# A change to a kernel

A Trainium2 kernel in Tile. Each change is traced through the code before it is run; then its result is given, and at the end why.

## The inputs

From the reference program:

~~~python
D_MODEL = 2048
BATCH = 1
SEQ = 256
DEPTH = 2
MIX_WIDTH = D_MODEL
ATTN_WIDTH = MIX_WIDTH // 2
RWKV_WIDTH = MIX_WIDTH - ATTN_WIDTH
HEAD_DIM = 64
ATTN_HEADS = ATTN_WIDTH // HEAD_DIM
ATTN_KV_HEADS = 4
ATTN_GROUP = ATTN_HEADS // ATTN_KV_HEADS
KV_WIDTH = ATTN_KV_HEADS * HEAD_DIM
WINDOW = 128
ATTN_BLOCK = WINDOW
ROPE_THETA = 10000.0
RWKV_HEAD = 64
RWKV_HEADS = RWKV_WIDTH // RWKV_HEAD
DECAY_LORA = max(32, int(round(1.8 * RWKV_WIDTH ** 0.5 / 32)) * 32)
AAA_LORA = max(32, int(round(1.8 * RWKV_WIDTH ** 0.5 / 32)) * 32)
MV_LORA = max(32, int(round(1.3 * RWKV_WIDTH ** 0.5 / 32)) * 32)
GATE_LORA = max(32, int(round(0.6 * RWKV_WIDTH ** 0.8 / 32)) * 32)
RWKV_GN_EPS = 64e-5
FFN_HIDDEN = -(-8 * D_MODEL // (3 * 256)) * 256
LN_EPS = 1e-5
N_MOD = 6
DEEPNORM_ALPHA = (2.0 * DEPTH) ** 0.25
DEEPNORM_BETA = (8.0 * DEPTH) ** -0.25
ATTN_COLS = ATTN_WIDTH + 2 * KV_WIDTH
RWKV_COLS = 3 * RWKV_WIDTH + DECAY_LORA + AAA_LORA + GATE_LORA
~~~

The reference program's inputs, by name, type and shape:

~~~text
x: float32 [1, 256, 2048]
c: float32 [1, 2048]
positions: int32 [1, 256]
w_ada: float32 [2, 2048, 12288]
b_ada: float32 [2, 12288]
w_in: float32 [2, 2048, 4896]
attn_sinks: float32 [2, 16]
rwkv_mu: float32 [2, 3360]
rwkv_w0: float32 [2, 1024]
rwkv_w2: float32 [2, 64, 1024]
rwkv_a0: float32 [2, 1024]
rwkv_a2: float32 [2, 64, 1024]
rwkv_g2: float32 [2, 160, 1024]
rwkv_k_k: float32 [2, 1024]
rwkv_k_a: float32 [2, 1024]
rwkv_r_k: float32 [2, 16, 64]
rwkv_gn_w: float32 [2, 1024]
rwkv_gn_b: float32 [2, 1024]
rwkv_v0: float32 [1, 1024]
rwkv_v1: float32 [1, 1024, 32]
rwkv_v2: float32 [1, 32, 1024]
w_out: float32 [2, 2048, 2048]
ln1_w: float32 [2, 2048]
ln1_b: float32 [2, 2048]
w_gate_up: float32 [2, 2048, 11264]
w_down: float32 [2, 5632, 2048]
ln2_w: float32 [2, 2048]
ln2_b: float32 [2, 2048]
~~~

## The kernel

This version passes the check below. Parts that the changes do not touch are left out, as marked.

~~~python
import math
from contextlib import ExitStack
import concourse.bass as bass
import concourse.tile as tile
from concourse import mybir
from concourse.masks import make_identity
from concourse._compat import with_exitstack
F32 = mybir.dt.float32
F32R = mybir.dt.float32r
I32 = mybir.dt.int32
AF = mybir.ActivationFunctionType
ALU = mybir.AluOpType
AX = mybir.AxisListType
PSUM = bass.MemoryType.PSUM
DRAM = bass.MemoryType.DRAM
P = 128
D = 2048
T = 256
L = 2
KT = D // P
F = 5632
N_IN = 4896
AW = 1024
KVW = 256
RW = 1024
NPAIR = 8
CH = 64
NCH = T // CH
R0 = AW + 2 * KVW
LORA0 = R0 + 3 * RW
THETA = 10000.0
GN_EPS = 64e-5
LN_EPS = 1e-5
ALPHA = (2.0 * L) ** 0.25
DECAY = math.exp(-0.5)
NEG = -3.0e38
TWO_PI = 2.0 * math.pi
@with_exitstack
def hybrid_trunk_kernel(
    ctx: ExitStack,
    tc: tile.TileContext,
# ... lines 42 to 45 left out
):
    nc = tc.nc
    V, S, G, PE = nc.vector, nc.scalar, nc.gpsimd, nc.tensor
    dma = nc.sync.dma_start
    const = ctx.enter_context(tc.tile_pool(name="const", bufs=1))
    lhsp = ctx.enter_context(tc.tile_pool(name="lhsp", bufs=17))
    wp = ctx.enter_context(tc.tile_pool(name="wp", bufs=2))
    adap = ctx.enter_context(tc.tile_pool(name="adap", bufs=1))
    acc_ps = ctx.enter_context(tc.tile_pool(name="acc_ps", bufs=4, space=PSUM))
    ps = ctx.enter_context(tc.tile_pool(name="ps", bufs=4, space=PSUM))
    dram = ctx.enter_context(tc.tile_pool(name="dram", bufs=1, space=DRAM))
    def bank(name="mb"):
        return ps.tile([P, 512], F32, tag="mb", name=name)
    ident = const.tile([P, P], F32, name="ident")
    make_identity(nc, ident)
    bones = const.tile([P, P], F32, name="bones")
# ... lines 62 to 64 left out
    cent = const.tile([P, P], F32, name="cent")
    V.scalar_tensor_tensor(cent, bones, -1.0 / 64, ident, ALU.mult, ALU.add)
    rmask = const.tile([P, T], F32, name="rmask")
    V.memset(rmask, 1.0)
    V.memset(rmask.rearrange("p (c s) -> p c s", s=CH)[:, :, 0:1], 0.0)
    amask = const.tile([P, P], F32, name="amask")
    G.memset(amask, 1.0)
    for r0, c0, cmp in ((64, 0, ALU.is_gt), (0, 64, ALU.is_ge), (64, 64, ALU.is_ge)):
        blk = amask[r0:r0 + 64, c0:c0 + 64]
        G.affine_select(out=blk, in_=blk, pattern=[[1, 64]], compare_op=cmp, fill=0.0,
                        base=0, channel_multiplier=-1)
    G.memset(amask[0:64, 0:64], 0.0)
    wmask = const.tile([P, 2, P], F32, name="wmask")
    G.memset(wmask, 0.0)
    G.affine_select(out=wmask[:, 0, :], in_=wmask[:, 0, :], pattern=[[1, P]],
                    compare_op=ALU.is_gt, fill=NEG, base=0, channel_multiplier=-1)
    G.affine_select(out=wmask[:, 1, :], in_=wmask[:, 1, :], pattern=[[-1, P]],
                    compare_op=ALU.is_ge, fill=NEG, base=0, channel_multiplier=1)
    tinit = const.tile([P, 8, 32], F32, name="tinit")
# ... lines 84 to 86 left out
        G.affine_select(out=blk, in_=blk, pattern=[[-4, 8], [1, 32]], compare_op=ALU.is_equal,
                        fill=0.0, base=-q, channel_multiplier=0)
    mhalf = const.tile([P, 8], F32, name="mhalf")
    G.memset(mhalf, -0.5)
    PC = {}
    par = [const.tile([P, 2, P], F32, name=f"par{l}") for l in range(L)]
    DN = 27 + 8 * 6
    der = [const.tile([P, DN], F32, name=f"der{l}") for l in range(L)]
    mods = [const.tile([P, 6 * KT], F32, name=f"mods{l}") for l in range(L)]
    nsink = [const.tile([P, 16], F32, name=f"nsink{l}") for l in range(L)]
    with tc.tile_pool(name="setup", bufs=1) as sp:
        for l in range(L):
            prow = sp.tile([P, 2, P], F32, tag="prow", name=f"prow{l}")
# ... lines 100 to 122 left out
            V.tensor_copy(par[l].rearrange("p a b -> p (a b)"), pt[:, 0:2 * P])
    def prm(l, nm, i, n=1):
        o = PC[nm] + i
        return par[l][:, o // P, o % P:o % P + n]
    DO = {"omu": 0, "w0h": 27, "a0h": 35, "kah": 43, "okah": 51, "v0h": 59, "kkh": 67}
    def drv(l, nm, i, n=1):
        return der[l][:, DO[nm] + i:DO[nm] + i + n]
    for l in range(L):
# ... lines 131 to 139 left out
    cond = const.tile([P, KT], F32, name="cond")
    dma(cond, c.rearrange("b (p j) -> (b p) j", j=KT))
    S.activation(cond, cond, AF.Silu)
    cosk = const.tile([P, 2, 32], F32, name="cosk")
    sink_ = const.tile([P, 2, 32], F32, name="sink_")
    cosq = const.tile([P, 2, 32], F32, name="cosq")
    sinq = const.tile([P, 2, 32], F32, name="sinq")
    with tc.tile_pool(name="rope", bufs=1) as rp:
        import numpy as np
        inv = (np.float32(THETA) ** (-np.arange(0, 64, 2, dtype=np.float32) / np.float32(64))).astype(np.float32)
        invt = rp.tile([P, 32], F32, name="invt")
        for i in range(32):
            G.memset(invt[:, i:i + 1], float(inv[i]))
        posi = rp.tile([P, 2], I32, name="posi")
        dma(posi, positions.rearrange("b (t p) -> p (b t)", p=P), allow_slow_non_contiguous=True)
        posf = rp.tile([P, 2], F32, name="posf")
        V.tensor_copy(posf, posi)
        ang = rp.tile([P, 2, 32], F32, name="ang")
        for t in range(2):
            V.tensor_scalar_mul(ang[:, t, :], invt, posf[:, t:t + 1])
        kf = rp.tile([P, 2, 32], F32, name="kf")
# ... lines 161 to 166 left out
        for cc in (c1, c2, c3):
            V.scalar_tensor_tensor(ang, kf, -cc, ang, ALU.mult, ALU.add)
        lim = 3.1415925
        rc = rp.tile([P, 2, 32], F32, name="rc")
        V.tensor_scalar_add(rc, ang, math.pi / 2)
        wrap = rp.tile([P, 2, 32], F32, name="wrap")
# ... lines 173 to 180 left out
    def ada_steps(l, mod, half):
        src = w_ada[l].rearrange("(p j) n -> p j n", j=KT)
        n0 = mod * D + half * 1024
        acc = adap.tile([P, 1024], F32, tag="aacc", name="aacc")
        for j in range(KT):
            t = adap.tile([P, 1024], F32, tag="ast", name="ast", bufs=3)
            dma(t, src[:, j, n0:n0 + 1024])
            if j == 0:
                V.tensor_scalar_mul(acc, t, cond[:, 0:1])
            else:
                V.scalar_tensor_tensor(acc, t, cond[:, j:j + 1], acc, ALU.mult, ALU.add)
            yield
        col = mod * KT + half * 8
        for q in range(2):
            b = bank()
            for i in range(4):
                PE.transpose(b[:, i * P:(i + 1) * P], acc[:, (4 * q + i) * P:(4 * q + i + 1) * P], ident)
            V.reduce_sum(mods[l][:, col + 4 * q:col + 4 * q + 4], b.rearrange("p (i k) -> p i k", k=P), axis=AX.X)
        m = mods[l][:, col:col + 8]
        V.scalar_tensor_tensor(m, m, 1.0 if mod in (1, 4) else 0.0, prm(l, "b_ada", col, 8), ALU.add, ALU.add)
        yield
    def ada_all(units):
        for u in units:
            yield from ada_steps(*u)
    def halves(l, *ms):
        return [(l, m, h) for m in ms for h in (0, 1)]
    for _ in ada_all([(0, 1, 0), (0, 0, 0), (0, 1, 1), (0, 0, 1)]):
        pass
    ada_rest = ada_all(halves(0, 2, 4, 3, 5) + halves(1, 1, 0, 2, 4, 3, 5))
    def pump(n=1):
        for _ in range(n):
            next(ada_rest, None)
    def md(l, mod, kt, n=1):
        return mods[l][:, mod * KT + kt:mod * KT + kt + n]
    def split_lhs(name="lh"):
        return lhsp.tile([P, 2, T], F32R, tag="lhs", name=name)
    def make_u(pool, xt, scale, bias):
        us = []
        for k2 in range(KT // 2):
            b = bank().rearrange("p (k t) -> p k t", k=2)
            for i in range(2):
                for t in range(2):
                    PE.transpose(b[:, i, t * P:(t + 1) * P], xt[t][:, (2 * k2 + i) * P:(2 * k2 + i + 1) * P], ident)
            for i in range(2):
                kt = 2 * k2 + i
                uf = pool.tile([P, T], F32, tag="uf", name="uf", bufs=2)
                S.activation(uf, b[:, i, :], AF.Identity, bias=bias(kt), scale=scale(kt))
                u = split_lhs("u")
                V.tensor_copy(u[:, 0, :], uf)
                V.tensor_tensor(u[:, 1, :], uf, u[:, 0, :].bitcast(F32), ALU.subtract)
                us.append(u)
        return us
    def stream(srcs, W, kts, lhs, pieces, banks, first=True, last=True, pump_every=1):
        nk = max(1, 2048 // W)
        nk = 1 << (nk.bit_length() - 1)
        no = max(1, 1024 // W)
        n = len(kts)
        for i0 in range(0, n, nk):
            m = min(nk, n - i0)
            raw = wp.tile([P, 2048], F32, tag="raw", name="raw", bufs=3)
            rv = raw[:, 0:m * W].rearrange("p (k w) -> p k w", w=W)
            for dst, src in srcs(rv, kts[i0], m):
                dma(dst, src)
            for o0 in range(0, m, no):
                mo = min(no, m - o0)
                hi = wp.tile([P, 1024], F32R, tag="hi", name="hi", bufs=3)
                lo = wp.tile([P, 1024], F32R, tag="lo", name="lo", bufs=2)
                fl = raw[:, o0 * W:(o0 + mo) * W]
                S.copy(hi[:, 0:mo * W], fl)
                V.tensor_tensor(lo[:, 0:mo * W], fl, hi[:, 0:mo * W].bitcast(F32), ALU.subtract)
                for o in range(mo):
                    i = i0 + o0 + o
                    lt = lhs[i]
                    st, sp_ = first and i == 0, last and i == n - 1
                    for t in range(2):
                        xh, xl = lt[:, 0, t * P:(t + 1) * P], lt[:, 1, t * P:(t + 1) * P]
                        for q, (c0, w) in enumerate(pieces):
                            bt = banks[t][q][:, 0:w]
                            PE.matmul(bt, lhsT=xh, rhs=hi[:, o * W + c0:o * W + c0 + w], start=st, stop=False)
                            PE.matmul(bt, lhsT=xh, rhs=lo[:, o * W + c0:o * W + c0 + w], start=False, stop=False)
                        for q, (c0, w) in enumerate(pieces):
                            bt = banks[t][q][:, 0:w]
                            PE.matmul(bt, lhsT=xl, rhs=hi[:, o * W + c0:o * W + c0 + w], start=False, stop=sp_)
                pump(pump_every)
    def acc_banks(n):
        return [[acc_ps.tile([P, 512], F32, tag="acc", name="acc") for _ in range(n)] for _ in range(2)]
    def cols(w, c0, width):
        wv = w.rearrange("(k p) n -> p k n", p=P)
        def f(rv, k0, m):
            return [(rv, wv[:, k0:k0 + m, c0:c0 + width])]
        return f
    yd = dram.tile([L, NPAIR, P, T], F32, name="yd")
    vfirst = dram.tile([NPAIR, P, T], F32, name="vfirst")
    x1d = dram.tile([2, P, D], F32, name="x1d")
    def shift_mix(l, xs, src, ci, rows=P):
        S.activation(xs, src, AF.Copy, scale=drv(l, "omu", ci)[0:rows])
        V.scalar_tensor_tensor(xs[:, 1:T], src[:, 0:T - 1], prm(l, "mu", ci)[0:rows], xs[:, 1:T], ALU.mult, ALU.add)
    def split_y(y):
        yl = split_lhs("yl")
        S.copy(yl[:, 0, :], y)
        V.tensor_tensor(yl[:, 1, :], y, yl[:, 0, :].bitcast(F32), ALU.subtract)
        return yl
    def mixer(l, us, mixp, env):
        ys = [None] * KT
        pb = mixp
        pa_cm = tc.tile_pool(name=f"pre{l}", bufs=1, reuse_waits="tile")
        pa = pa_cm.__enter__()
        bk = acc_banks(1)
        stream(cols(w_in[l], LORA0, 288), 288, list(range(KT)), us, [(0, 288)], bk)
        stl = [pa.tile([P, 512], F32, tag="stg", name="stg", bufs=2) for _ in range(2)]
        for t in range(2):
            S.copy(stl[t][:, 0:288], bk[t][0][:, 0:288])
        xwa = pa.tile([P, T], F32, name="xwa")
        gda = pb.tile([P, T], F32, name="gda")
        gdb = pb.tile([32, T], F32, name="gdb")
        twd = pa.tile([P, T], F32, name="twd")
# ... lines 297 to 308 left out
        vx = pa.tile([P, NPAIR, CH + T], F32, name="vx")
# ... lines 310 to 312 left out
        for q in range(2):
            stv = [pa.tile([P, 512], F32, tag="stg", name="stg", bufs=2) for _ in range(2)]
# ... lines 315 to 327 left out
        if l > 0:
            v1t = pa.tile([P, NPAIR, 32], F32, name="v1t")
            dma(v1t, rwkv_v1[l - 1].rearrange("(q p) n -> p q n", p=P))
            hv = twd[64:96, :]
            b = bank()
            for p in range(NPAIR):
                PE.matmul(b[64:96, 0:T], lhsT=v1t[:, p, :], rhs=vx[:, p, CH:], start=(p == 0), stop=(p == NPAIR - 1))
            S.copy(hv, b[64:96, 0:T])
            for p2 in range(4):
                b = bank()
                v2t = pa.tile([P, T], F32, tag="w2a2", name="v2t", bufs=2)
                dma(v2t[64:96, :], rwkv_v2[l - 1, :, p2 * T:(p2 + 1) * T])
                for i in range(2):
                    p = 2 * p2 + i
                    PE.matmul(b[:, i * T:(i + 1) * T], lhsT=v2t[64:96, i * P:(i + 1) * P], rhs=hv, start=True, stop=True)
                for i in range(2):
                    p = 2 * p2 + i
                    gt = pa.tile([P, T], F32, tag="t_tha", name="gt", bufs=2)
                    S.activation(gt, b[:, i * T:(i + 1) * T], AF.Tanh, scale=0.5, bias=drv(l, "v0h", p))
                    vf = pa.tile([P, T], F32, tag="t_e2", name="vf", bufs=2)
                    dma(vf, vfirst[p])
                    V.tensor_sub(vf, vf, vx[:, p, CH:])
                    V.scalar_tensor_tensor(vf, gt, 1.0, vf, ALU.add, ALU.mult)
                    V.scalar_tensor_tensor(vx[:, p, CH:], vf, 0.5, vx[:, p, CH:], ALU.mult, ALU.add)
        wrk = w_in[l][:, R0:R0 + 2 * RW].rearrange("(k p) (s n) -> p k s n", p=P, s=2)
        deferred = []
        for g in range(4):
            gsl = slice(g * T, (g + 1) * T)
            w2a2 = pa.tile([P, T], F32, tag="w2a2", name="w2a2", bufs=2)
            dma(w2a2[0:64, :], rwkv_w2[l, :, gsl])
            dma(w2a2[64:128, :], rwkv_a2[l, :, gsl])
            g2a = pb.tile([P, T], F32, tag="g2a", name="g2a", bufs=2)
            dma(g2a, rwkv_g2[l, 0:P, gsl])
            g2b = pb.tile([32, T], F32, tag="g2b", name="g2b", bufs=1)
            dma(g2b, rwkv_g2[l, P:P + 32, gsl])
            bk = acc_banks(1)
            def rk_cols(rv, k0, m, g=g):
                return [(rv[:, :, s * 256:(s + 1) * 256], wrk[:, k0:k0 + m, s, g * 256:(g + 1) * 256]) for s in range(2)]
            stream(rk_cols, 512, list(range(KT)), us, [(0, 512)], bk)
            stg = [pa.tile([P, 512], F32, tag="stg", name="stg", bufs=2) for _ in range(2)]
            for t in range(2):
                S.copy(stg[t][:, 0:512], bk[t][0])
            zb, ab, ssb, bnb = bank("zb"), bank("ab"), None, None
            for i in range(2):
                p = 2 * g + i
                PE.matmul(zb[:, i * T:(i + 1) * T], lhsT=w2a2[0:64, i * P:(i + 1) * P], rhs=twd[0:64, :], start=True, stop=True)
            for i in range(2):
                p = 2 * g + i
                PE.matmul(ab[:, i * T:(i + 1) * T], lhsT=w2a2[64:128, i * P:(i + 1) * P], rhs=xwa[64:128, :],
                          start=True, stop=True)
            st = {}
            nscr = dram.tile([2, 2, NCH, 2, 32, 32], F32, tag="nscr", name="nscr", bufs=2)
            tscr = dram.tile([2, 2, NCH, 2, 32, 32], F32, tag="tscr", name="tscr", bufs=2)
            for i in range(2):
# ... lines 382 to 387 left out
                xr = pa.tile([P, T], F32, tag="t_xr", name="xr", bufs=2)
                xk = pa.tile([P, T], F32, tag="t_xk", name="xk", bufs=2)
                shift_mix(l, xk, tb[:, T:2 * T], 8 + p)
                shift_mix(l, xr, tb[:, 0:T], p)
                lw = pa.tile([P, T], F32, tag="t_s", name="lw", bufs=3)
                S.activation(lw, zb[:, i * T:(i + 1) * T], AF.Tanh, scale=0.5, bias=drv(l, "w0h", p))
                tha = pa.tile([P, T], F32, tag="t_tha", name="tha", bufs=2)
                S.activation(tha, ab[:, i * T:(i + 1) * T], AF.Tanh, scale=0.5, bias=drv(l, "a0h", p))
                V.tensor_scalar(lw, lw, -0.5 * DECAY, -0.5 * DECAY, ALU.mult, ALU.add)
                V.tensor_tensor_scan(lw, rmask, lw, 0.0, ALU.mult, ALU.add)
                lwv = lw.rearrange("p (c s) -> p c s", s=CH)
                e1 = pb.tile([P, NCH, CH + 1], F32, tag="e1", name="e1", bufs=3)
                V.memset(e1[:, :, 0:1], 1.0)
                S.activation(e1[:, :, 1:CH + 1], lwv, AF.Exp)
                e2 = pa.tile([P, T], F32, tag="t_e2", name="e2", bufs=2)
                S.activation(e2, lw, AF.Exp, scale=-1.0)
                e2v = e2.rearrange("p (c s) -> p c s", s=CH)
                kkn = pa.tile([P, T], F32, tag="t_kkn", name="kkn", bufs=2)
# ... lines 406 to 410 left out
                rs = pb.tile([64, NCH, 2], F32, tag="rs", name="rs", bufs=4)
                rsf = rs.rearrange("p c h -> p (c h)")
                V.tensor_scalar_max(rsf, ssb[0:64, 0:2 * NCH], 1e-24)
                V.reciprocal(rsf, rsf)
                xkv = xk.rearrange("p (c s) -> p c s", s=CH)
                ar = pb.tile([P, NCH, 2 * CH], F32, tag="ar", name="ar", bufs=3)
                bkc = pa.tile([P, NCH, 2 * CH], F32, tag="bkc", name="bkc", bufs=2)
                V.scalar_tensor_tensor(ar[:, :, 0:CH], xkv, drv(l, "kkh", p), e1[:, :, 0:CH], ALU.mult, ALU.mult)
                kb2 = pa.tile([P, T], F32, tag="t_kkn", name="kb2", bufs=2)
                V.tensor_scalar(kb2, tha, prm(l, "k_k", p), prm(l, "k_k", p), ALU.mult, ALU.add)
                V.tensor_mul(kb2, kb2, xk)
                V.tensor_mul(bkc[:, :, 0:CH], kb2.rearrange("p (c s) -> p c s", s=CH), e2v)
                kp = pa.tile([P, T], F32, tag="t_s", name="kp", bufs=3)
                V.tensor_scalar(kp, tha, drv(l, "kah", p), drv(l, "okah", p), ALU.mult, ALU.add)
                V.tensor_mul(kp, kp, xk)
                V.tensor_mul(bkc[:, :, CH:], kp.rearrange("p (c s) -> p c s", s=CH), e2v)
                V.tensor_mul(ar[:, :, CH:], xr.rearrange("p (c s) -> p c s", s=CH), e1[:, :, 1:CH + 1])
                am, nn = [], []
                for h in range(2):
                    hs = slice(64 * h, 64 * h + 64)
                    aa = bank("aa")
                    for cc in range(NCH):
                        PE.matmul(aa[:, cc * P:(cc + 1) * P], lhsT=bkc[hs, cc, :], rhs=ar[hs, cc, :], start=True, stop=True)
                    aav = aa.rearrange("p (c s) -> p c s", s=P)
                    n_ = pb.tile([64, NCH, CH], F32, tag="nn", name="nn", bufs=4)
                    V.tensor_mul(n_, aav[0:64, :, 0:CH], rs[:, :, h:h + 1].to_broadcast([64, NCH, CH]))
                    a_ = pb.tile([P, NCH, P], F32, tag=f"am{h}", name="am", bufs=3)
                    V.tensor_mul(a_, aav, amask.unsqueeze(1).to_broadcast([P, NCH, P]))
                    for b_ in range(2):
                        dma(nscr[i, h, :, b_].rearrange("c s t -> s c t"),
                            n_[32 * b_:32 * b_ + 32, :, 32 * b_:32 * b_ + 32])
                    am.append(a_)
                    nn.append(n_)
                V.scalar_tensor_tensor(xr, xr, prm(l, "r_k", p), kp, ALU.mult, ALU.mult)
                bnb = bank("bnb")
                PE.matmul(bnb[:, 0:T], lhsT=bones, rhs=xr, start=True, stop=True)
                bv = pb.tile([P, T], F32, tag="bv", name="bv", bufs=3)
                V.tensor_mul(bv, bnb[:, 0:T], vx[:, p, CH:])
                V.tensor_mul(bkc, bkc, e1[:, :, CH:CH + 1].to_broadcast([P, NCH, P]))
                kb = bank("kb")
                for cc in range(NCH):
                    PE.transpose(kb[:, cc * P:(cc + 1) * P], bkc[:, cc, :], ident)
                bkt = pb.tile([P, NCH, P], F32, tag="bkt", name="bkt", bufs=3)
                S.copy(bkt.rearrange("p c s -> p (c s)"), kb)
                vb = bank("vb")
                for cc in range(NCH):
                    PE.matmul(vb[:, cc * P:(cc + 1) * P], lhsT=vx[:, p, cc * CH:cc * CH + P], rhs=cent,
                              start=True, stop=True)
                uv = pb.tile([P, NCH, P], F32, tag="uv", name="uv", bufs=3)
                S.copy(uv.rearrange("p c s -> p (c s)"), vb)
                st[i] = dict(ar=ar, e1=e1, am=am, nn=nn, bv=bv, bkt=bkt, uv=uv, rs=rs, p=p)
            if g == 3:
                pa_cm.__exit__(None, None, None)
            nb = pb.tile([P, 32, 32], F32, tag="nb", name="nb", bufs=1)
            ns = nscr.rearrange("a h c b s t -> (a h c b) (s t)")
            for q in range(4):
                dma(nb[32 * q:32 * q + 32].rearrange("p s t -> p (s t)"), ns)
            tt = pb.tile([P, 8, 32], F32, tag="ttl", name="ttl", bufs=1)
            G.tensor_copy(tt, tinit)
            for s in range(31):
                cm, w = s // 4 + 1, 31 - s
                tmp = pb.tile([P, 8, 31], F32, tag="tmp", name="tmp", bufs=1)
                V.tensor_tensor(tmp[:, 0:cm, 0:w], nb[:, s:s + 1, s + 1:].to_broadcast([P, cm, w]),
                                tt[:, 0:cm, s:s + 1].to_broadcast([P, cm, w]), ALU.mult)
                V.tensor_add(tt[:, 0:cm, s + 1:], tt[:, 0:cm, s + 1:], tmp[:, 0:cm, 0:w])
            tv = tscr.rearrange("a h c b (k q) t -> q (a h c b) k t", q=4)
            for q in range(4):
                dma(tv[q], tt[32 * q:32 * q + 32])
            for i in range(2):
                tm = pb.tile([64, 2 * NCH, CH], F32, tag="tm", name="tm", bufs=2)
                G.memset(tm[32:64, :, 0:32], 0.0)
                for b_ in range(2):
                    dma(tm[32 * b_:32 * b_ + 32, :, 32 * b_:32 * b_ + 32],
                        tscr[i, :, :, b_].rearrange("h c s t -> s (h c) t"))
                t1 = pb.tile([32, 2 * NCH, 32], F32, tag="t1", name="t1", bufs=1)
                V.transpose(t1, tm[0:32, :, 0:32])
                m1 = bank("m1")
                for h in range(2):
                    for cc in range(NCH):
                        e = h * NCH + cc
                        PE.matmul(m1[32:64, e * 32:(e + 1) * 32], lhsT=st[i]["nn"][h][0:32, cc, 32:64], rhs=t1[:, e, :],
                                  start=True, stop=True)
                m1s = pb.tile([64, 2 * NCH, 32], F32, tag="m1s", name="m1s", bufs=1)
                V.tensor_copy(m1s[32:64].rearrange("p e s -> p (e s)"), m1[32:64, 0:T])
                m2 = bank("m2")
                for e in range(2 * NCH):
                    PE.matmul(m2[0:32, e * 32:(e + 1) * 32], lhsT=m1s[32:64, e, :], rhs=tm[32:64, e, 32:64],
                              start=True, stop=True)
                V.tensor_copy(tm[0:32, :, 32:64], m2[0:32, 0:T].rearrange("p (e s) -> p e s", s=32))
                st[i]["tm"] = tm
            os_ = pb.tile([P, 2, 2 * P], F32, tag="os", name="os_", bufs=1)
            sb = [None, None]
            for cc in range(NCH):
                xb = bank("xb")
# ... lines 505 to 513 left out
                xs = pb.tile([64, 2 * P], F32, tag="xs", name="xs", bufs=2)
# ... lines 515 to 522 left out
                    V.tensor_mul(st[i]["uv"][0:64, cc, :].rearrange("p (h s) -> p h s", s=CH),
                                 ub[0:64, i * P:(i + 1) * P].rearrange("p (h s) -> p h s", s=CH),
                                 st[i]["rs"][:, cc, :].unsqueeze(2).to_broadcast([64, 2, CH]))
# ... lines 526 to 545 left out
                if cc < NCH - 1:
                    for i in range(2):
                        s_ = st[i]
                        el = s_["e1"][:, cc, CH:CH + 1]
                        sn = pb.tile([P, P], F32, tag=f"st{i}", name="sn", bufs=2)
                        if cc > 0:
                            se = pb.tile([P, P], F32, tag=f"se{i}", name="se", bufs=1)
# ... lines 553 to 561 left out
            gb = bank("gb")
            for i in range(2):
                p = 2 * g + i
                PE.matmul(gb[:, i * T:(i + 1) * T], lhsT=g2a[:, i * P:(i + 1) * P], rhs=gda, start=True, stop=False)
                PE.matmul(gb[:, i * T:(i + 1) * T], lhsT=g2b[:, i * P:(i + 1) * P], rhs=gdb, start=False, stop=True)
            osf = os_.rearrange("p c n -> p (c n)")
            sq = pb.tile([P, 4 * P], F32, tag="sq", name="sq", bufs=1)
            S.activation(sq, osf, AF.Square)
            vr = pb.tile([P, 8], F32, tag="vr", name="vr", bufs=1)
# ... lines 571 to 580 left out
            for i in range(2):
                p = 2 * g + i
                yt = pb.tile([P, T], F32, tag="yt", name="yt", bufs=2)
                y = yt
                S.activation(y, oc[:, i * T:(i + 1) * T], AF.Identity, scale=prm(l, "gn_w", p), bias=prm(l, "gn_b", p))
                V.tensor_add(y, y, st[i]["bv"])
                V.tensor_mul(y, y, gb[:, i * T:(i + 1) * T])
                if g < 3:
# ... lines 589 to 591 left out
        with tc.tile_pool(name=f"att{l}", bufs=1, reuse_waits="tile") as pt:
            qT = pt.tile([P, NPAIR, T], F32, name="qT")
            kT = pt.tile([P, 4, T], F32, name="kT")
            vt = pt.tile([P, 2, KVW], F32, name="vt")
            wa = w_in[l].rearrange("(k p) n -> p k n", p=P)
            def a_cols(rv, k0, m):
                return [(rv[:, :, 0:512], wa[:, k0:k0 + m, AW:AW + 512]), (rv[:, :, 512:1024], wa[:, k0:k0 + m, 0:512])]
            def rope(src, dst, nh, cs, sn, t, dup):
                n = nh * 64
                a = pt.tile([P, 512], F32, tag="ra", name="ra", bufs=1)
                b = pt.tile([P, 512], F32, tag="rb", name="rb", bufs=1)
# ... lines 603 to 612 left out
            def do_q(banks_q, q0):
                qr = [pt.tile([P, 512], F32, tag="qr", name="qr", bufs=2) for _ in range(2)]
                for t in range(2):
                    rope(banks_q[t], qr[t].rearrange("p (h u d) -> p h u d", u=1, d=64), 8, cosq, sinq, t, 1)
                for i2 in range(2):
                    b = bank()
                    for i in range(2):
                        for t in range(2):
                            PE.transpose(b[:, i * T + t * P:i * T + (t + 1) * P],
                                         qr[t][:, (2 * i2 + i) * P:(2 * i2 + i + 1) * P], ident)
                    S.copy(qT[:, q0 + 2 * i2:q0 + 2 * i2 + 2, :].rearrange("p a t -> p (a t)"), b)
            bk = acc_banks(2)
            stream(a_cols, 1024, list(range(KT)), us, [(0, 512), (512, 512)], bk)
            kr = [pt.tile([P, 512], F32, tag="qr", name="kr", bufs=2) for _ in range(2)]
# ... lines 627 to 640 left out
            for kv in range(4):
                mx = pt.tile([P, 8], F32, tag="mx", name="mx", bufs=2)
                pp = {}
                sb_ = {}
                for par_ in range(2):
# ... lines 646 to 654 left out
                    for n in (1, 0):
                        w = P * (n + 1)
                        for j in range(2):
                            pr = pt.tile([P, w], F32, tag=f"pr{n}", name="pr", bufs=5)
# ... lines 659 to 663 left out
                nm = pt.tile([P, 8], F32, tag="nm", name="nm", bufs=2)
                es = pt.tile([P, 8], F32, tag="es", name="es", bufs=2)
                den = pt.tile([P, 8], F32, tag="den", name="den", bufs=2)
# ... lines 667 to 682 left out
                for h in range(4):
# ... lines 684 to 687 left out
                    pts[h] = pt.tile([P, 3 * P], F32, tag="pts", name="pts", bufs=3)
# ... lines 689 to 702 left out
            for p in range(6):
                yf = pt.tile([P, T], F32, tag="yf", name="yf", bufs=1)
                dma(yf, yd[l, p])
                ys[8 + p] = split_y(yf)
        return ys
    def bcast_row(dst, l, mod):
        for q in range(4):
            b = bank()
            for i in range(4):
                PE.matmul(b[:, i * P:(i + 1) * P], lhsT=md(l, mod, 4 * q + i).to_broadcast([P, P]), rhs=ident,
                          start=True, stop=True)
            S.copy(dst[:, q * 512:(q + 1) * 512], b)
    def norm_stats(fp, z, t):
        stt = fp.tile([P, 4, 6], F32, tag="bst", name="bst", bufs=2)
        for q in range(4):
            V.bn_stats(stt[:, q, :], z[:, t, q * 512:(q + 1) * 512])
        mv = fp.tile([P, 2], F32, tag="bmv", name="bmv", bufs=2)
        V.bn_aggr(mv, stt.rearrange("p a b -> p (a b)"))
        rs = fp.tile([P, 2], F32, tag="brs", name="brs", bufs=2)
# ... lines 722 to 727 left out
    def ab_cols(fp, l, wn, bn_, l2, scm, shm):
        a = fp.tile([P, KT], F32, tag="aco", name="aco", bufs=1)
        b = fp.tile([P, KT], F32, tag="bco", name="bco", bufs=1)
        V.tensor_mul(a, prm(l, wn, 0, KT), md(l2, scm, 0, KT))
        V.tensor_mul(b, prm(l, bn_, 0, KT), md(l2, scm, 0, KT))
        V.tensor_add(b, b, md(l2, shm, 0, KT))
        return a, b
    def channel(l, ys, fp):
        z = fp.tile([P, 2, D], F32, name="z")
        gtb = fp.tile([P, D], F32, tag="gt", name="gtb")
        bcast_row(gtb, l, 2)
        for n in range(2):
            bk = acc_banks(2)
            stream(cols(w_out[l], n * 1024, 1024), 1024, list(range(KT)), ys, [(0, 512), (512, 512)], bk)
            for t in range(2):
                for q in range(2):
                    o = n * 1024 + q * 512
                    xt = fp.tile([P, 512], F32, tag="xres", name="xres", bufs=2)
# ... lines 746 to 756 left out
        lw = fp.tile([P, D], F32, tag="lnw", name="lnw", bufs=2)
        dma(lw, ln1_w[l:l + 1, :].to_broadcast([P, D]))
        lb = fp.tile([P, D], F32, tag="lnw", name="lnb", bufs=2)
# ... lines 760 to 766 left out
        gtf = fp.tile([P, D], F32, tag="gt", name="gtf")
        wg = w_gate_up[l].rearrange("(k p) (s n) -> p k s n", p=P, s=2)
        first = True
        for lo_g, hi_g in ((0, 6), (6, 11)):
            hts = []
            for f in range(lo_g, hi_g):
                def gu(rv, k0, m, f=f):
                    return [(rv[:, :, s * 512:(s + 1) * 512], wg[:, k0:k0 + m, s, f * 512:(f + 1) * 512]) for s in range(2)]
                bk = acc_banks(2)
                stream(gu, 1024, list(range(KT)), us, [(0, 512), (512, 512)], bk)
                hh = []
                for t in range(2):
                    sg = fp.tile([P, 512], F32, tag="sg", name="sg", bufs=2)
# ... lines 780 to 782 left out
                for k2 in range(2):
# ... lines 784 to 788 left out
                    ht = fp.tile([P, 2, 2 * T], F32R, tag="ht", name="ht", bufs=12)
# ... lines 790 to 795 left out
            for n in range(2):
# ... lines 797 to 799 left out
                for t in range(2):
                    for q in range(2):
                        o = n * 1024 + q * 512
                        zq = z[:, t, o:o + 512]
                        tp = fp.tile([P, 512], F32, tag="xres", name="tp", bufs=2)
# ... lines 805 to 809 left out
        lw = fp.tile([P, D], F32, tag="lnw", name="lnw", bufs=2)
        dma(lw, ln2_w[l:l + 1, :].to_broadcast([P, D]))
        lb = fp.tile([P, D], F32, tag="lnw", name="lnb", bufs=2)
# ... lines 813 to 828 left out
    with tc.tile_pool(name="xin", bufs=1) as xp:
        xt = xp.tile([P, 2, D], F32, name="xt")
        dma(xt, x[0].rearrange("(t p) d -> p t d", p=P))
        us = make_u(xp, [xt[:, 0, :], xt[:, 1, :]], lambda kt: md(0, 1, kt), lambda kt: md(0, 0, kt))
    for l in range(L):
        with tc.tile_pool(name=f"mix{l}", bufs=1, reuse_waits="tile") as mp:
            ys = mixer(l, us, mp, None)
        with tc.tile_pool(name=f"ffn{l}", bufs=1, reuse_waits="tile") as fp:
            us = channel(l, ys, fp)
_INS = ["x", "c", "positions", "w_ada", "b_ada", "w_in", "attn_sinks", "rwkv_mu", "rwkv_w0", "rwkv_w2",
        "rwkv_a0", "rwkv_a2", "rwkv_g2", "rwkv_k_k", "rwkv_k_a", "rwkv_r_k", "rwkv_gn_w", "rwkv_gn_b",
        "rwkv_v0", "rwkv_v1", "rwkv_v2", "w_out", "ln1_w", "ln1_b", "w_gate_up", "w_down", "ln2_w", "ln2_b"]
_OUTS = [((1, T, D), "float32")]
def kernel(**inputs):
# ... lines 843 to 849 left out
    for name in _INS:
        a = _np.ascontiguousarray(inputs[name])
        arrays[f"in_{name}_dram"] = a
        args.append(nc.dram_tensor(f"in_{name}_dram", a.shape, _mybir.dt.from_np(a.dtype), kind="ExternalInput").ap())
    for i, (shape, dtype) in enumerate(_OUTS):
        dt = _mybir.dt.from_np(_np.dtype(dtype))
        args.append(nc.dram_tensor(f"out_{i}_dram", shape, dt, kind="ExternalOutput").ap())
# ... lines 857 to 862 left out
~~~

## The check

Each version is built for the chip and then run in the instruction-level simulator with its race detector on. The run must end, and the outputs must be finite and agree with the reference within bounds. A version can fail by a data race, a semaphore race, a deadlock, NaN or inf, wrong values, a read of memory that it has not written, or a refusal by the build. The simulator fills memory that was never written with NaN and refuses most reads of bytes that still belong to an earlier tile. Tile gives a tile its slot at its first write; tiles of one tag take their slots in the order in which the code first writes them, while other ready work may be reordered; a deadlock over slots is found when the kernel is built. The race detector takes semaphore waits and drains, with what follows from them, as order. Queue order serves between TensorE's matmuls and transposes, except in the row-tile case below; on another engine it does not order a compute instruction's write after an earlier compute instruction's read, whatever the distance. It also counts as data races, when nothing orders them, two engines on one PSUM bank and 32-partition quadrant, reads included; two matmuls from different row tiles of one tiling mode into one bank and quadrant; and two Pool instructions in which different Q7 cores both read or both write the same 16 partitions, the cores being counted from each operand's start partition. A wait on an engine's compute instruction covers its earlier compute instructions. Most reads of SBUF or PSUM bytes last written under another tensor's name are refused, padding included.

## Change 1, to the kernel above

~~~diff
--- before.py
+++ after.py
@@ -183,7 +183,7 @@
         n0 = mod * D + half * 1024
         acc = adap.tile([P, 1024], F32, tag="aacc", name="aacc")
         for j in range(KT):
-            t = adap.tile([P, 1024], F32, tag="ast", name="ast", bufs=3)
+            t = adap.tile([P, 1024], F32, tag="ast", name="ast", bufs=2)
             dma(t, src[:, j, n0:n0 + 1024])
             if j == 0:
                 V.tensor_scalar_mul(acc, t, cond[:, 0:1])
@@ -199,16 +199,25 @@
         m = mods[l][:, col:col + 8]
         V.scalar_tensor_tensor(m, m, 1.0 if mod in (1, 4) else 0.0, prm(l, "b_ada", col, 8), ALU.add, ALU.add)
         yield
+    done = set()
     def ada_all(units):
         for u in units:
             yield from ada_steps(*u)
+            done.add(u)
+    def need(l, *ms):
+        for m in ms:
+            while (l, m, 0) not in done or (l, m, 1) not in done:
+                next(ada_rest)
     def halves(l, *ms):
         return [(l, m, h) for m in ms for h in (0, 1)]
     for _ in ada_all([(0, 1, 0), (0, 0, 0), (0, 1, 1), (0, 0, 1)]):
         pass
     ada_rest = ada_all(halves(0, 2, 4, 3, 5) + halves(1, 1, 0, 2, 4, 3, 5))
-    def pump(n=1):
-        for _ in range(n):
+    pace = [0.0, 0.0]
+    def pump():
+        pace[1] += pace[0]
+        while pace[1] >= 1.0:
+            pace[1] -= 1.0
             next(ada_rest, None)
     def md(l, mod, kt, n=1):
         return mods[l][:, mod * KT + kt:mod * KT + kt + n]
@@ -230,38 +239,32 @@
                 V.tensor_tensor(u[:, 1, :], uf, u[:, 0, :].bitcast(F32), ALU.subtract)
                 us.append(u)
         return us
-    def stream(srcs, W, kts, lhs, pieces, banks, first=True, last=True, pump_every=1):
-        nk = max(1, 2048 // W)
-        nk = 1 << (nk.bit_length() - 1)
+    def stream(srcs, W, kts, lhs, pieces, banks, first=True, last=True):
         no = max(1, 1024 // W)
         n = len(kts)
-        for i0 in range(0, n, nk):
-            m = min(nk, n - i0)
-            raw = wp.tile([P, 2048], F32, tag="raw", name="raw", bufs=3)
-            rv = raw[:, 0:m * W].rearrange("p (k w) -> p k w", w=W)
-            for dst, src in srcs(rv, kts[i0], m):
+        for i0 in range(0, n, no):
+            m = min(no, n - i0)
+            raw = wp.tile([P, 1024], F32, tag="raw", name="raw", bufs=5)
+            for dst, src in srcs(raw[:, 0:m * W].rearrange("p (k w) -> p k w", w=W), kts[i0], m):
                 dma(dst, src)
-            for o0 in range(0, m, no):
-                mo = min(no, m - o0)
-                hi = wp.tile([P, 1024], F32R, tag="hi", name="hi", bufs=3)
-                lo = wp.tile([P, 1024], F32R, tag="lo", name="lo", bufs=2)
-                fl = raw[:, o0 * W:(o0 + mo) * W]
-                S.copy(hi[:, 0:mo * W], fl)
-                V.tensor_tensor(lo[:, 0:mo * W], fl, hi[:, 0:mo * W].bitcast(F32), ALU.subtract)
-                for o in range(mo):
-                    i = i0 + o0 + o
-                    lt = lhs[i]
-                    st, sp_ = first and i == 0, last and i == n - 1
-                    for t in range(2):
-                        xh, xl = lt[:, 0, t * P:(t + 1) * P], lt[:, 1, t * P:(t + 1) * P]
-                        for q, (c0, w) in enumerate(pieces):
-                            bt = banks[t][q][:, 0:w]
-                            PE.matmul(bt, lhsT=xh, rhs=hi[:, o * W + c0:o * W + c0 + w], start=st, stop=False)
-                            PE.matmul(bt, lhsT=xh, rhs=lo[:, o * W + c0:o * W + c0 + w], start=False, stop=False)
-                        for q, (c0, w) in enumerate(pieces):
-                            bt = banks[t][q][:, 0:w]
-                            PE.matmul(bt, lhsT=xl, rhs=hi[:, o * W + c0:o * W + c0 + w], start=False, stop=sp_)
-                pump(pump_every)
+            hi = wp.tile([P, 1024], F32R, tag="hi", name="hi", bufs=3)
+            lo = wp.tile([P, 1024], F32R, tag="lo", name="lo", bufs=2)
+            fl = raw[:, 0:m * W]
+            S.copy(hi[:, 0:m * W], fl)
+            V.tensor_tensor(lo[:, 0:m * W], fl, hi[:, 0:m * W].bitcast(F32), ALU.subtract)
+            for o in range(m):
+                lt = lhs[i0 + o]
+                st, sp_ = first and i0 + o == 0, last and i0 + o == n - 1
+                for t in range(2):
+                    xh, xl = lt[:, 0, t * P:(t + 1) * P], lt[:, 1, t * P:(t + 1) * P]
+                    for q, (c0, w) in enumerate(pieces):
+                        bt = banks[t][q][:, 0:w]
+                        PE.matmul(bt, lhsT=xh, rhs=hi[:, o * W + c0:o * W + c0 + w], start=st, stop=False)
+                        PE.matmul(bt, lhsT=xh, rhs=lo[:, o * W + c0:o * W + c0 + w], start=False, stop=False)
+                    for q, (c0, w) in enumerate(pieces):
+                        bt = banks[t][q][:, 0:w]
+                        PE.matmul(bt, lhsT=xl, rhs=hi[:, o * W + c0:o * W + c0 + w], start=False, stop=sp_)
+            pump()
     def acc_banks(n):
         return [[acc_ps.tile([P, 512], F32, tag="acc", name="acc") for _ in range(n)] for _ in range(2)]
     def cols(w, c0, width):
@@ -326,7 +329,7 @@
                     if l == 0:
                         dma(vfirst[p], vx[:, p, CH:])
         if l > 0:
-            v1t = pa.tile([P, NPAIR, 32], F32, name="v1t")
+            v1t = pa.tile([P, NPAIR, 32], F32, tag="w2a2", name="v1t", bufs=1)
             dma(v1t, rwkv_v1[l - 1].rearrange("(q p) n -> p q n", p=P))
             hv = twd[64:96, :]
             b = bank()
@@ -335,7 +338,7 @@
             S.copy(hv, b[64:96, 0:T])
             for p2 in range(4):
                 b = bank()
-                v2t = pa.tile([P, T], F32, tag="w2a2", name="v2t", bufs=2)
+                v2t = pa.tile([P, T], F32, tag="w2a2", name="v2t", bufs=1)
                 dma(v2t[64:96, :], rwkv_v2[l - 1, :, p2 * T:(p2 + 1) * T])
                 for i in range(2):
                     p = 2 * p2 + i
@@ -350,24 +353,21 @@
                     V.scalar_tensor_tensor(vf, gt, 1.0, vf, ALU.add, ALU.mult)
                     V.scalar_tensor_tensor(vx[:, p, CH:], vf, 0.5, vx[:, p, CH:], ALU.mult, ALU.add)
         wrk = w_in[l][:, R0:R0 + 2 * RW].rearrange("(k p) (s n) -> p k s n", p=P, s=2)
-        deferred = []
-        for g in range(4):
-            gsl = slice(g * T, (g + 1) * T)
-            w2a2 = pa.tile([P, T], F32, tag="w2a2", name="w2a2", bufs=2)
-            dma(w2a2[0:64, :], rwkv_w2[l, :, gsl])
-            dma(w2a2[64:128, :], rwkv_a2[l, :, gsl])
-            g2a = pb.tile([P, T], F32, tag="g2a", name="g2a", bufs=2)
-            dma(g2a, rwkv_g2[l, 0:P, gsl])
-            g2b = pb.tile([32, T], F32, tag="g2b", name="g2b", bufs=1)
-            dma(g2b, rwkv_g2[l, P:P + 32, gsl])
+        def project(g):
             bk = acc_banks(1)
-            def rk_cols(rv, k0, m, g=g):
+            def rk_cols(rv, k0, m):
                 return [(rv[:, :, s * 256:(s + 1) * 256], wrk[:, k0:k0 + m, s, g * 256:(g + 1) * 256]) for s in range(2)]
             stream(rk_cols, 512, list(range(KT)), us, [(0, 512)], bk)
             stg = [pa.tile([P, 512], F32, tag="stg", name="stg", bufs=2) for _ in range(2)]
             for t in range(2):
                 S.copy(stg[t][:, 0:512], bk[t][0])
-            zb, ab, ssb, bnb = bank("zb"), bank("ab"), None, None
+            return stg
+        def prepare(g, stg):
+            gsl = slice(g * T, (g + 1) * T)
+            w2a2 = pa.tile([P, T], F32, tag="w2a2", name="w2a2", bufs=1)
+            dma(w2a2[0:64, :], rwkv_w2[l, :, gsl])
+            dma(w2a2[64:128, :], rwkv_a2[l, :, gsl])
+            zb, ab = bank("zb"), bank("ab")
             for i in range(2):
                 p = 2 * g + i
                 PE.matmul(zb[:, i * T:(i + 1) * T], lhsT=w2a2[0:64, i * P:(i + 1) * P], rhs=twd[0:64, :], start=True, stop=True)
@@ -376,8 +376,7 @@
                 PE.matmul(ab[:, i * T:(i + 1) * T], lhsT=w2a2[64:128, i * P:(i + 1) * P], rhs=xwa[64:128, :],
                           start=True, stop=True)
             st = {}
-            nscr = dram.tile([2, 2, NCH, 2, 32, 32], F32, tag="nscr", name="nscr", bufs=2)
-            tscr = dram.tile([2, 2, NCH, 2, 32, 32], F32, tag="tscr", name="tscr", bufs=2)
+            nscr = dram.tile([2, 2, NCH, CH, CH], F32, tag="nscr", name="nscr", bufs=3)
             for i in range(2):
                 p = 2 * g + i
                 tb = bank("tb")
@@ -396,9 +395,11 @@
                 V.tensor_scalar(lw, lw, -0.5 * DECAY, -0.5 * DECAY, ALU.mult, ALU.add)
                 V.tensor_tensor_scan(lw, rmask, lw, 0.0, ALU.mult, ALU.add)
                 lwv = lw.rearrange("p (c s) -> p c s", s=CH)
-                e1 = pb.tile([P, NCH, CH + 1], F32, tag="e1", name="e1", bufs=3)
+                e1 = pa.tile([P, NCH, CH + 1], F32, tag="e1", name="e1", bufs=2)
                 V.memset(e1[:, :, 0:1], 1.0)
                 S.activation(e1[:, :, 1:CH + 1], lwv, AF.Exp)
+                el = pb.tile([P, NCH, 1], F32, tag="el", name="el", bufs=4)
+                G.tensor_copy(el, e1[:, :, CH:CH + 1])
                 e2 = pa.tile([P, T], F32, tag="t_e2", name="e2", bufs=2)
                 S.activation(e2, lw, AF.Exp, scale=-1.0)
                 e2v = e2.rearrange("p (c s) -> p c s", s=CH)
@@ -413,7 +414,7 @@
                 V.tensor_scalar_max(rsf, ssb[0:64, 0:2 * NCH], 1e-24)
                 V.reciprocal(rsf, rsf)
                 xkv = xk.rearrange("p (c s) -> p c s", s=CH)
-                ar = pb.tile([P, NCH, 2 * CH], F32, tag="ar", name="ar", bufs=3)
+                ar = pb.tile([P, NCH, 2 * CH], F32, tag="ar", name="ar", bufs=4)
                 bkc = pa.tile([P, NCH, 2 * CH], F32, tag="bkc", name="bkc", bufs=2)
                 V.scalar_tensor_tensor(ar[:, :, 0:CH], xkv, drv(l, "kkh", p), e1[:, :, 0:CH], ALU.mult, ALU.mult)
                 kb2 = pa.tile([P, T], F32, tag="t_kkn", name="kb2", bufs=2)
@@ -425,46 +426,48 @@
                 V.tensor_mul(kp, kp, xk)
                 V.tensor_mul(bkc[:, :, CH:], kp.rearrange("p (c s) -> p c s", s=CH), e2v)
                 V.tensor_mul(ar[:, :, CH:], xr.rearrange("p (c s) -> p c s", s=CH), e1[:, :, 1:CH + 1])
-                am, nn = [], []
+                am = []
                 for h in range(2):
                     hs = slice(64 * h, 64 * h + 64)
                     aa = bank("aa")
                     for cc in range(NCH):
                         PE.matmul(aa[:, cc * P:(cc + 1) * P], lhsT=bkc[hs, cc, :], rhs=ar[hs, cc, :], start=True, stop=True)
                     aav = aa.rearrange("p (c s) -> p c s", s=P)
-                    n_ = pb.tile([64, NCH, CH], F32, tag="nn", name="nn", bufs=4)
+                    n_ = pa.tile([64, NCH, CH], F32, tag="nn", name="nn", bufs=2)
                     V.tensor_mul(n_, aav[0:64, :, 0:CH], rs[:, :, h:h + 1].to_broadcast([64, NCH, CH]))
-                    a_ = pb.tile([P, NCH, P], F32, tag=f"am{h}", name="am", bufs=3)
+                    a_ = pb.tile([P, NCH, P], F32, tag=f"am{h}", name="am", bufs=4)
                     V.tensor_mul(a_, aav, amask.unsqueeze(1).to_broadcast([P, NCH, P]))
-                    for b_ in range(2):
-                        dma(nscr[i, h, :, b_].rearrange("c s t -> s c t"),
-                            n_[32 * b_:32 * b_ + 32, :, 32 * b_:32 * b_ + 32])
+                    dma(nscr[i, h].rearrange("c s t -> s c t"), n_)
                     am.append(a_)
-                    nn.append(n_)
                 V.scalar_tensor_tensor(xr, xr, prm(l, "r_k", p), kp, ALU.mult, ALU.mult)
                 bnb = bank("bnb")
                 PE.matmul(bnb[:, 0:T], lhsT=bones, rhs=xr, start=True, stop=True)
-                bv = pb.tile([P, T], F32, tag="bv", name="bv", bufs=3)
+                bv = pb.tile([P, T], F32, tag="bv", name="bv", bufs=4)
                 V.tensor_mul(bv, bnb[:, 0:T], vx[:, p, CH:])
                 V.tensor_mul(bkc, bkc, e1[:, :, CH:CH + 1].to_broadcast([P, NCH, P]))
                 kb = bank("kb")
                 for cc in range(NCH):
                     PE.transpose(kb[:, cc * P:(cc + 1) * P], bkc[:, cc, :], ident)
-                bkt = pb.tile([P, NCH, P], F32, tag="bkt", name="bkt", bufs=3)
+                bkt = pb.tile([P, NCH, P], F32, tag="bkt", name="bkt", bufs=4)
                 S.copy(bkt.rearrange("p c s -> p (c s)"), kb)
                 vb = bank("vb")
                 for cc in range(NCH):
                     PE.matmul(vb[:, cc * P:(cc + 1) * P], lhsT=vx[:, p, cc * CH:cc * CH + P], rhs=cent,
                               start=True, stop=True)
-                uv = pb.tile([P, NCH, P], F32, tag="uv", name="uv", bufs=3)
+                uv = pb.tile([P, NCH, P], F32, tag="uv", name="uv", bufs=4)
                 S.copy(uv.rearrange("p c s -> p (c s)"), vb)
-                st[i] = dict(ar=ar, e1=e1, am=am, nn=nn, bv=bv, bkt=bkt, uv=uv, rs=rs, p=p)
-            if g == 3:
-                pa_cm.__exit__(None, None, None)
+                st[i] = dict(ar=ar, el=el, am=am, bv=bv, bkt=bkt, uv=uv, rs=rs, p=p)
+            return st, nscr
+        def invert(g, st, nscr):
             nb = pb.tile([P, 32, 32], F32, tag="nb", name="nb", bufs=1)
-            ns = nscr.rearrange("a h c b s t -> (a h c b) (s t)")
+            ns = nscr.rearrange("a h c s t -> (a h c) s t")
             for q in range(4):
-                dma(nb[32 * q:32 * q + 32].rearrange("p s t -> p (s t)"), ns)
+                for b_ in range(2):
+                    o = 32 * q + 16 * b_
+                    dma(nb[o:o + 16], ns[:, 32 * b_:32 * b_ + 32, 32 * b_:32 * b_ + 32])
+            nn = pb.tile([32, 4 * NCH, 32], F32, tag="nno", name="nno", bufs=1)
+            dma(nn, ns[:, 0:32, 32:64].rearrange("e s t -> s e t"))
+            tscr = dram.tile([2, 2, 2, NCH, 32, 32], F32, tag="tscr", name="tscr", bufs=2)
             tt = pb.tile([P, 8, 32], F32, tag="ttl", name="ttl", bufs=1)
             G.tensor_copy(tt, tinit)
             for s in range(31):
@@ -473,24 +476,24 @@
                 V.tensor_tensor(tmp[:, 0:cm, 0:w], nb[:, s:s + 1, s + 1:].to_broadcast([P, cm, w]),
                                 tt[:, 0:cm, s:s + 1].to_broadcast([P, cm, w]), ALU.mult)
                 V.tensor_add(tt[:, 0:cm, s + 1:], tt[:, 0:cm, s + 1:], tmp[:, 0:cm, 0:w])
-            tv = tscr.rearrange("a h c b (k q) t -> q (a h c b) k t", q=4)
+            tv = tscr.rearrange("b a h c (k q) t -> q (b a h c) k t", q=4)
             for q in range(4):
                 dma(tv[q], tt[32 * q:32 * q + 32])
             for i in range(2):
-                tm = pb.tile([64, 2 * NCH, CH], F32, tag="tm", name="tm", bufs=2)
+                tm = pb.tile([64, 2 * NCH, CH], F32, tag="tm", name="tm", bufs=3)
                 G.memset(tm[32:64, :, 0:32], 0.0)
                 for b_ in range(2):
                     dma(tm[32 * b_:32 * b_ + 32, :, 32 * b_:32 * b_ + 32],
-                        tscr[i, :, :, b_].rearrange("h c s t -> s (h c) t"))
-                t1 = pb.tile([32, 2 * NCH, 32], F32, tag="t1", name="t1", bufs=1)
+                        tscr[b_, i].rearrange("h c s t -> s (h c) t"))
+                m1s = pb.tile([64, 2 * NCH, 32], F32, tag="m1s", name="m1s", bufs=1)
+                t1 = m1s[0:32]
                 V.transpose(t1, tm[0:32, :, 0:32])
                 m1 = bank("m1")
                 for h in range(2):
                     for cc in range(NCH):
                         e = h * NCH + cc
-                        PE.matmul(m1[32:64, e * 32:(e + 1) * 32], lhsT=st[i]["nn"][h][0:32, cc, 32:64], rhs=t1[:, e, :],
+                        PE.matmul(m1[32:64, e * 32:(e + 1) * 32], lhsT=nn[:, (2 * i + h) * NCH + cc, :], rhs=t1[:, e, :],
                                   start=True, stop=True)
-                m1s = pb.tile([64, 2 * NCH, 32], F32, tag="m1s", name="m1s", bufs=1)
                 V.tensor_copy(m1s[32:64].rearrange("p e s -> p (e s)"), m1[32:64, 0:T])
                 m2 = bank("m2")
                 for e in range(2 * NCH):
@@ -498,6 +501,7 @@
                               start=True, stop=True)
                 V.tensor_copy(tm[0:32, :, 32:64], m2[0:32, 0:T].rearrange("p (e s) -> p e s", s=32))
                 st[i]["tm"] = tm
+        def recur(g, st):
             os_ = pb.tile([P, 2, 2 * P], F32, tag="os", name="os_", bufs=1)
             sb = [None, None]
             for cc in range(NCH):
@@ -546,7 +550,7 @@
                 if cc < NCH - 1:
                     for i in range(2):
                         s_ = st[i]
-                        el = s_["e1"][:, cc, CH:CH + 1]
+                        el = s_["el"][:, cc, :]
                         sn = pb.tile([P, P], F32, tag=f"st{i}", name="sn", bufs=2)
                         if cc > 0:
                             se = pb.tile([P, P], F32, tag=f"se{i}", name="se", bufs=1)
@@ -559,6 +563,11 @@
                             else:
                                 V.tensor_copy(sn[hs, hs], db[hs, i * CH:(i + 1) * CH])
                         sb[i] = sn
+            gsl = slice(g * T, (g + 1) * T)
+            g2a = pb.tile([P, T], F32, tag="g2a", name="g2a", bufs=1)
+            dma(g2a, rwkv_g2[l, 0:P, gsl])
+            g2b = pb.tile([32, T], F32, tag="g2b", name="g2b", bufs=1)
+            dma(g2b, rwkv_g2[l, P:P + 32, gsl])
             gb = bank("gb")
             for i in range(2):
                 p = 2 * g + i
@@ -580,7 +589,7 @@
                                  sq[:, (2 * c2 + i) * P:(2 * c2 + i + 1) * P], ident)
             for i in range(2):
                 p = 2 * g + i
-                yt = pb.tile([P, T], F32, tag="yt", name="yt", bufs=2)
+                yt = pb.tile([P, T], F32, tag="yt", name="yt", bufs=1)
                 y = yt
                 S.activation(y, oc[:, i * T:(i + 1) * T], AF.Identity, scale=prm(l, "gn_w", p), bias=prm(l, "gn_b", p))
                 V.tensor_add(y, y, st[i]["bv"])
@@ -589,6 +598,16 @@
                     dma(yd[l, p], y)
                 else:
                     ys[8 + p] = split_y(y)
+        sts = []
+        for g in range(4):
+            stg = project(g)
+            sts.append(prepare(g, stg))
+            if g == 3:
+                pa_cm.__exit__(None, None, None)
+            invert(g, *sts[g])
+            if g > 0:
+                recur(g - 1, sts[g - 1][0])
+        recur(3, sts[3][0])
         with tc.tile_pool(name=f"att{l}", bufs=1, reuse_waits="tile") as pt:
             qT = pt.tile([P, NPAIR, T], F32, name="qT")
             kT = pt.tile([P, 4, T], F32, name="kT")
@@ -831,6 +850,7 @@
         dma(xt, x[0].rearrange("(t p) d -> p t d", p=P))
         us = make_u(xp, [xt[:, 0, :], xt[:, 1, :]], lambda kt: md(0, 1, kt), lambda kt: md(0, 0, kt))
     for l in range(L):
+        pace[0] = 1.0
         with tc.tile_pool(name=f"mix{l}", bufs=1, reuse_waits="tile") as mp:
             ys = mixer(l, us, mp, None)
         with tc.tile_pool(name=f"ffn{l}", bufs=1, reuse_waits="tile") as fp:
~~~

### Trace

1. The diff in order.
 - `ast` goes to bufs=2.
 - `done` and `need` are added, and `pump` is now paced by `pace`.
 - `stream` uses `raw` [P,1024] bufs=5, one `hi`/`lo` per raw tile.
 - `v1t`, `v2t` and `w2a2` share tag `w2a2` at bufs=1.
 - The group body is split into `project`, `prepare`, `invert` and `recur`; `nscr` is [2,2,4,64,64] bufs=3.
 - `e1` moves to `pa` bufs=2, and `el` (pb, bufs=4) is new.
 - `ar`, `am0`/`am1`, `bv`, `bkt`, `uv` go to 4; `nn` moves to `pa` bufs=2.
 - `invert` loads `nb` in 8 DMAs and adds `nno`; `tscr` is reordered; `tm` goes to bufs=3; `t1` becomes `m1s[0:32]`.
 - `g2a`/`g2b` load in `recur`; `yt` bufs=1.
 - The driver loop runs `recur(g - 1)` after `invert(g)`; `pace[0] = 1.0` is set per layer.

2. Pump count. `pace[1] += 1.0` then one `next`, so one step per chunk. W=288 gives no=3 and 6 chunks (before: nk=4 split 3+1, so 8). Each unit takes 16+1=17 yields. Layer 0's channel reads modulation 2 first: two units, 34 steps. The four `project` streams alone give 4×8=32, the LORA stream 6, and `a_cols` 16, totalling 54. Modulations 4 and 3 need 6 units, 102 steps, after `w_out`'s 32. That gives 86 from the named streams, and the v stream and second q stream stand in left-out lines. Two fewer per layer than before; with the v stream at 16 and the second q stream at 8 the sum is 110, above 102. `need` is defined and not called in the printed lines. Whether a left-out call passes `pump_every` is not visible.

3. Stream arithmetic. For W=512, i0=0,2,..,14, m=2, `lhs[i0 + o]`; start only at i=0, stop only at i=15. For W=288, i0=0..15 step 3, with a last m of 1; 864 columns fit in 1024. `raw` is written over 0:m*W, exactly what `fl` reads. Nothing uncovered is read.

4. Tag `w2a2`: `v1t` is 8·32·4=1024 bytes, and so is [P,256]. `v1t` is last read by the `b[64:96, 0:T]` matmuls, before `v2t`'s first DMA in code; each `v2t` is last read before the next. `w2a2` of group g is last read by `ab`. One slot serves in code order without a cycle. `v2t[64:96]` is the only part read.

5. The new DRAM layout. `dma(nscr[i, h].rearrange("c s t -> s c t"), n_)` stores the full 64×64 blocks, so every byte is written. `ns` is 16 blocks; `nb[o:o + 16]` takes [16,32,32] at o=0,16,32,..,112. Partition is 32q+16b+e. `tv` is `q (b a h c) k t`, the same 16b+e order, and `tscr[b_, i]` reads [h,c,s,t] back. `nn[:, (2*i+h)*NCH+cc, :]` follows (a h c). Indices agree.

6. `t1 = m1s[0:32]`: transpose writes partitions 0–31 and the copy writes 32–63, disjoint. The m1 matmul has K on partitions 0–31 for both operands; m2 has 32–63 for both. Legal, and each half is written before it is read.

7. `el`: `G.tensor_copy(el, e1[:, :, CH:CH + 1])` is SBUF to SBUF, and its source is written by the Exp above. `s_["el"][:, cc, :]` is [P,1], the old shape. The Trainium skill's GPSIMD page bars only PSUM from this engine, and neither operand is there.

8. Space. pb grows: `ar`, `bkt`, `uv`, `tm`, `nno` 2048 each, `am0`+`am1` 4096, `bv` 1024, `el` small, about 15.4 KB. It loses `nn` 4096, `e1` 3120, and `g2a`, `yt`, `t1` 1024 each, about 10.3 KB. pa: `e1` +2080, `nn` +2048, `v1t` and `w2a2` −2048. `raw` −4096 and `ast` −4096. The net is slightly negative; the total did not grow.

9. Live counts under the new order: prepare 0, invert 0, prepare 1, invert 1, recur 0, prepare 2, invert 2, recur 1. Before recur 0, groups 0 and 1 are both live, with two tiles each per tag. `ar`, `el`, `bv`, `bkt`, `uv`, `am0`, `am1` and `rs` each need 4 and have 4. `nscr` has 3 and `tscr` is consumed inside `invert`. `nb`, `nno`, `ttl`, `m1s` are consumed inside `invert` too.

10. `tm` is the remaining one: `tm = pb.tile([64, 2 * NCH, CH], ..., bufs=3)` inside `for i in range(2)` of `invert`, then `st[i]["tm"] = tm`. Tiles by number: invert 0 makes tm0, tm1; invert 1 makes tm2, tm3. Three slots hold tm0, tm1, tm2. tm3's first write, `G.memset(tm[32:64, :, 0:32], 0.0)`, needs tm0 released. tm0 is kept in `st` for `recur(0, ...)`, whose exact reading lines are left out, though `invert` hands over its result by nothing else. So tm0 is released only once recur 0's reads are done, and recur 0 follows invert 1 in the code.

11. Can recur 0 be reordered ahead of tm3's memset? Other ready work may move, but tiles of one tag are first written in code order. Invert 1, i=1 calls `bank("m1")` and `bank("m2")`, both tag `mb`. Their first writes depend on tm3: `V.transpose(t1, tm[0:32, :, 0:32])` feeds the m1 matmuls. Recur 0's first tile is `xb = bank("xb")`, also tag `mb` and later in code; `ub` comes after it in the same tag. So xb's first write stands behind m1(i=1)'s.

12. The ring: tm3 memset → slot of tm0 → recur 0's matmuls with tm0 → `mb` tiles of recur 0 → `mb` tile m1 of invert 1, i=1 → t1 → tm3. Could tm0's reads bypass `mb`? The inverse is applied by matmul, TensorE writes only PSUM, and the solved values are read from `ub[0:64, ...]` beside `xb`, a `bank` name. The `acc` pool is used in printed code only through `acc_banks`. `mb` having 4 slots does not help, since the block is first-write order, not slot count.

13. In the passing code each group made two `tm` tiles and then consumed them, so bufs=2 never had more than two live. The new pipeline needs 4 at g=1, and every other carried tag was set to 4. Group 0 alone (two tiles) builds; g=1 is the first trip that blocks, on layer 0.

14. Rest: `yt` bufs=1 is consumed by a DMA or `split_y` before the next; `pa` exits after prepare 3, and no printed `invert` or `recur` tile comes from `pa`. `e1` bufs=2 in pa is last read in `prepare`. No race stands out.

15. Weighing: the shortage of one `tm` slot closes a cycle on every schedule that keeps first-write order, and it is met while the kernel is built, before any value exists. The expectation is a deadlock over slots. The residual doubt is the left-out body of recur.

Verdict before the run: it deadlocks (chance of passing: 6 in 100).

### Result

The version deadlocked.

~~~text
DeadlockException: Deadlock detected!
Tile tm_2257 (needed by I-2258, InstMemset from kernel.py::484) is waiting for a slot of tag 'tm' (without tag= or offset=, a tile's tag is its name) of pool 'mix0' (bufs=3); all of that tag's slots are held by tm_1693, tm_1719, tm_2231.
Tile sn_2391 (needed by I-2394, InstMemset from kernel.py::560) is waiting for a slot of tag 'st0' of pool 'mix0' (bufs=2); all of that tag's slots are held by sn_2309, sn_2348.
Tile sn_2398 (needed by I-2401, InstMemset from kernel.py::560) is waiting for a slot of tag 'st1' of pool 'mix0' (bufs=2); all of that tag's slots are held by sn_2314, sn_2355.
Tile g2a_3133 (needed by I-3134, InstDMACopy from kernel.py::568) is waiting for a slot of tag 'g2a' (without tag= or offset=, a tile's tag is its name) of pool 'mix0' (bufs=1); all of that tag's slots are held by g2a_2429.
Tile g2b_3135 (needed by I-3136, InstDMACopy from kernel.py::570) is waiting for a slot of tag 'g2b' (without tag= or offset=, a tile's tag is its name) of pool 'mix0' (bufs=1); all of that tag's slots are held by g2b_2431.
Tile w2a2_3357 (needed by I-3358, InstDMACopy from kernel.py::368) is waiting for a slot of tag 'w2a2' (without tag= or offset=, a tile's tag is its name) of pool 'pre0' (bufs=1); all of that tag's slots are held by w2a2_2642.
Tile stg_3353 (needed by I-3355, InstTensorCopy from kernel.py::363) is waiting for a slot of tag 'stg' (without tag= or offset=, a tile's tag is its name) of pool 'pre0' (bufs=2); all of that tag's slots are held by stg_2638, stg_2639.
Tile acc_4069 (needed by I-4084, InstMatmult from kernel.py::262) is waiting for a slot of tag 'acc' (without tag= or offset=, a tile's tag is its name) of pool 'acc_ps' (bufs=4); all of that tag's slots are held by acc_3164, acc_3165, acc_4067, acc_4068.
[cut]
~~~

## Trying a fix

Steps 10 to 12 already found this fault: tm_2257, written at line 484, waits while tm_1693 and tm_1719 (invert 0) and tm_2231 (invert 1) hold all three slots. A fourth slot costs 2048 bytes; printed tiles already nearly fill SBUF, so `nno` takes the equally large slot of `sq`.

~~~diff
--- before.py
+++ after.py
@@ -466,5 +466,5 @@
                     o = 32 * q + 16 * b_
                     dma(nb[o:o + 16], ns[:, 32 * b_:32 * b_ + 32, 32 * b_:32 * b_ + 32])
-            nn = pb.tile([32, 4 * NCH, 32], F32, tag="nno", name="nno", bufs=1)
+            nn = pb.tile([32, 4 * NCH, 32], F32, tag="sq", name="nno", bufs=1)
             dma(nn, ns[:, 0:32, 32:64].rearrange("e s t -> s e t"))
             tscr = dram.tile([2, 2, 2, NCH, 32, 32], F32, tag="tscr", name="tscr", bufs=2)
@@ -481,5 +481,5 @@
                 dma(tv[q], tt[32 * q:32 * q + 32])
             for i in range(2):
-                tm = pb.tile([64, 2 * NCH, CH], F32, tag="tm", name="tm", bufs=3)
+                tm = pb.tile([64, 2 * NCH, CH], F32, tag="tm", name="tm", bufs=4)
                 G.memset(tm[32:64, :, 0:32], 0.0)
                 for b_ in range(2):
~~~

Four slots hold the `tm` tiles of two groups, so tm3 no longer waits for recur 0. `nno` and `sq` take turns in one 2048-byte slot: `nno` is last read by the m1 matmuls of `invert(g)`, before `recur(g - 1)` writes `sq`, and `sq` is used only inside `recur`, likely also in its left-out lines. No cycle follows, and the space total is unchanged. The doubt is a second fault, in values or races, that the deadlock hid. Chance of passing: 77 in 100.

The patched version passed the check.

The run confirms that four `tm` slots end the deadlock and that the kernel fits with `nno` in the slot of `sq` (not run on a chip). The patch cures the fault and keeps `invert(g)` ahead of `recur(g - 1)`. It gives up some overlap: the `nno` load of group g+1 waits for the `sq` of group g-1. That `sq` stays inside `recur` rested partly on left-out lines. Whether sharing that slot was needed was not tested.

## Why change 1 failed

The rule, stated in the check, is that tiles of one tag are first written in code order; a slot is free only after its holder's last use. With fewer slots than the code order keeps tiles live, the next first write waits, and the build deadlocks where the last use that would free a slot cannot run ahead of that write. Here invert 1 needed a fourth `tm` slot, and recur 0, which would have freed one, could not run ahead. Before the change, each group's two `tm` tiles were consumed before the next group made any, so `bufs=2` sufficed.

On a chip. The build stops while the instructions are being ordered, so no program exists and nothing reaches a chip.

The trace in hindsight. Steps 10 to 12 decided it, and the message confirms the holders that step 10 counted. The pump counts of 54 and 110 and the four live tiles for each carried tag recount.

Step 8 is loose on space. Layer 0 makes no `v1t`, so its `pre` phase saves 1024 bytes there rather than 2048, and by the printed tiles its total grows by about 0.1 KB. Layer 1, the larger of the two before the change, still shrinks.

Step 12's claim that the reads of `tm` need an `mb` bank rests on left-out lines of `recur`. The waiting `sn` tiles support it, but no printed row names `mb`. Step 11 calls `xb` the first tile of recur 0; `os_` is made before it, under the tag `os`, which has no part in the cycle.

The patched version keeps the rest of the change, so it settles for the check the doubts on pumping, the `nscr` layout, `t1` inside `m1s` and `el`.

To carry over. When a loop is pipelined so that a producer of group g is written before the consumer of group g-1, count for every tag carried between them the tiles live at that moment and compare each with its `bufs`. Then check whether the consumer's own tiles share a tag, such as `mb`, with the blocked producer. Before adding a slot, count the space it takes.
